# Forward pass of stacked gated FFNs, mixed attention and state-space mixers

A Trainium2 kernel in Tile, and a series of changes to it. Each change is traced through the code, then its result is given.

The kernel runs the twelve phases of `ALL` over one sequence of 256 rows, held in SBUF as the two tiles of `self.X` with 1024 columns each. `Weights` loads each weight block into one of three `raw` slots, and ScalarE and VectorE split it into a rounded part `wH` and a remainder `wL`, which `mm3` multiplies in three TensorE passes accumulated in PSUM. `plan` queues the blocks of all phases, and `next` asserts that the key asked for is the next one in that queue. Generators such as `diff` and `stick` are woven into the projections, because `step`, called each time a weight tile is taken, advances them at a set rate. The scheduler derives the semaphores from the reads and writes of tiles and hands a slot on only after every accessor of the earlier tile; the table preload and the last sigmoids are ordered explicitly.

## The inputs

The reference program's inputs, by name, type and shape:

~~~text
x: float32 [1, 256, 1024]
ffn1_norm: float32 [2, 1024]
ffn1_w_gate: float32 [2, 1024, 2816]
ffn1_w_up: float32 [2, 1024, 2816]
ffn1_w_down: float32 [2, 2816, 1024]
mix_norm: float32 [2, 1024]
w_in: float32 [2, 1024, 6944]
q_norm: float32 [2, 256]
w_uq: float32 [2, 256, 576]
kv_norm: float32 [2, 128]
w_ukv: float32 [2, 128, 768]
w_br_mla: float32 [2, 384, 1024]
w_br_moba: float32 [2, 384, 1024]
w_br_dil: float32 [2, 256, 1024]
w_out: float32 [2, 1024, 1024]
ffn2_norm: float32 [2, 1024]
ffn2_w_gate: float32 [2, 1024, 2816]
ffn2_w_up: float32 [2, 1024, 2816]
ffn2_w_down: float32 [2, 2816, 1024]
final_norm: float32 [1024]
ffn1_w_in_2: float32 [2, 1024, 5632]
ffn1_w_out_2: float32 [2, 2816, 1024]
ln1_g_2: float32 [2, 1024]
ln1_b_2: float32 [2, 1024]
w_mix_in_2: float32 [2, 1024, 11792]
gate_bias_2: float32 [2, 3, 1024]
diff_lambda_2: float32 [2, 4, 64]
diff_subln_g_2: float32 [2, 128]
ssm_conv_w_2: float32 [2, 4, 1536]
ssm_conv_b_2: float32 [2, 1536]
ssm_dt_bias_2: float32 [2, 16]
ssm_A_log_2: float32 [2, 16]
ssm_D_2: float32 [2, 16]
ssm_norm_g_2: float32 [2, 1024]
w_branch_2: float32 [2, 3, 1024, 1024]
w_mix_out_2: float32 [2, 1024, 1024]
ln2_g_2: float32 [2, 1024]
ln2_b_2: float32 [2, 1024]
ffn2_w_in_2: float32 [2, 1024, 5632]
ffn2_w_out_2: float32 [2, 2816, 1024]
ln3_g_2: float32 [2, 1024]
ln3_b_2: float32 [2, 1024]
~~~

## The kernel

This version passes the check below. Parts that the changes do not touch are left out, as marked.

~~~python
import itertools
import math
from collections import deque
from contextlib import ExitStack
import numpy as np
import concourse.bass as bass
import concourse.tile as tile
from concourse import mybir
F32 = mybir.dt.float32
F32R = mybir.dt.float32r
I32 = mybir.dt.int32
AF = mybir.ActivationFunctionType
OP = mybir.AluOpType
AX = mybir.AxisListType
S, D, FF = 256, 1024, 2816
KD = D // 128
NCHK = FF // 256
BIG = 1e30
ROOT2 = (2 * 2) ** 0.25
SLOPES = [float(np.float32(2.0) ** np.float32(-8.0 * (i + 1) / 18)) for i in range(18)]
EXPLN = "natural_log_exp_and_others"
def constants():
# ... lines 23 to 41 left out
    def table(f):
        d = np.concatenate([p[:, None] - p[None], p[:, None] + 128 - q[None]], 1)
        qq = np.concatenate([np.broadcast_to(p[:, None], (128, 128)),
                             np.broadcast_to(p[:, None] + 128, (128, 256))], 1)
        ok, val = f(d, qq - d, qq)
        return np.where(ok, val, -BIG)
    m1 = {
        "mla": table(lambda d, k, qq: (d >= 0, 0.0 * d)),
        "moba": table(lambda d, k, qq: (d >= 0, -1.0 * d)),
        "dil0": table(lambda d, k, qq: ((d >= 0) & (d <= 128), -1.0 * d)),
        "dil1": table(lambda d, k, qq: ((d >= 0) & (d % 4 == 0), -1.0 * d)),
        "dil2": table(lambda d, k, qq: ((d >= 0) & (d % 16 == 0), -1.0 * d)),
    }
    same = (p[:, None] // 64) == (p[None] // 64)
    zt = np.concatenate([np.where(p[:, None] < q[None], 0, -BIG),
                         np.where(p[:, None] < p[None], 0, -BIG)], 1)
    m2 = {
        "diff": table(lambda d, k, qq: (k // 64 <= qq // 64, 0.0 * d)),
        "upto": (p[:, None] <= p[None]) & same,
        "after": (p[:, None] > p[None]) & same,
        "chunk0": np.broadcast_to(p[:, None] < 64, (128, 128)),
        "chunk1": np.broadcast_to(p[:, None] >= 64, (128, 128)),
        "from": p[:, None] >= p[None],
        "ones": np.ones((128, 128)),
        "strict": zt,
    }
    res = {}
    for name, parts in (("glob", glob), ("m1", m1), ("m2", m2)):
        at, o = {}, 0
        for k, v in parts.items():
            at[k] = (o, v.shape[1])
            o += v.shape[1]
        res[name] = (np.ascontiguousarray(np.concatenate([np.asarray(v, np.float32) for v in parts.values()], 1)), at)
    return res
CONST = constants()
class Sub:
    def __init__(self, key, H, L):
        self.key, self.H, self.L = key, H, L
        self.nk, self.ncol = H.shape[1], H.shape[2]
class Weights:
    RAW, HL, JOB = 3, 6, 512
    def __init__(self, tc, ctx):
        self.nc, self.tc = tc.nc, tc
        self.raw = ctx.enter_context(tc.tile_pool(name="raw", bufs=self.RAW))
        self.hl = ctx.enter_context(tc.tile_pool(name="hl", bufs=self.HL))
        self.todo, self.ready = deque(), deque()
        self.fence, self.fenced = (), 0
        self.side, self.rate, self.owed = None, 0.0, 0.0
    def weave(self, side, rate):
        self.side, self.rate, self.owed = side, rate, 0.0
    def finish(self):
        if self.side is not None:
            for _ in self.side:
                pass
        self.side = None
    def step(self):
        self.owed += self.rate
        while self.side is not None and self.owed >= 1.0:
            self.owed -= 1.0
            try:
                next(self.side)
            except StopIteration:
                self.side = None
    def plan(self, key, ap, ks):
        self.todo += [(key, ap, ks, j) for j in range(ap.shape[1] // ks)]
    def make(self, pool):
        key, ap, ks, j = self.todo.popleft()
        _, nk, ncol = ap.shape
        if j == 0:
            self.cur = self.raw.tile([128, 2048], F32, name="raw")
            self.nc.sync.dma_start(self.cur[:, :nk * ncol].rearrange("p (k c) -> p k c", k=nk), ap)
        n = ks * ncol
        H = pool.tile([128, 1024], F32R, name="wH")
        L = pool.tile([128, 1024], F32R, name="wL")
        with ExitStack() as es:
# ... lines 117 to 120 left out
            for lo in range(0, n, self.JOB):
                hi = min(n, lo + self.JOB)
                raw = self.cur[:, j * n + lo:j * n + hi]
                self.nc.scalar.copy(H[:, lo:hi], raw)
                self.nc.vector.tensor_sub(L[:, lo:hi], raw, H[:, lo:hi].bitcast(F32))
        return Sub(key, *(x[:, :n].rearrange("p (k c) -> p k c", k=ks) for x in (H, L)))
    def prefetch(self, n):
        for _ in range(n):
            if self.todo:
                self.ready.append(self.make(self.hl))
    def next(self, key, pool=None):
        self.step()
        s = self.ready.popleft() if self.ready else self.make(pool or self.hl)
        assert s.key == key, (s.key, key)
        return s
class K:
    def __init__(self, ctx, tc, T, out, phases):
        nc = self.nc = tc.nc
        self.tc, self.T, self.out, self.phases = tc, T, out, phases
        self.V, self.A, self.P = nc.vector, nc.scalar, nc.tensor
        self.gp = ctx.enter_context(tc.tile_pool(name="glob", bufs=1))
        self.small = ctx.enter_context(tc.tile_pool(name="small", bufs=6))
        self.mp = ctx.enter_context(tc.tile_pool(name="mps", bufs=4, space=bass.MemoryType.PSUM))
        self.sp = ctx.enter_context(tc.tile_pool(name="sps", bufs=4, space=bass.MemoryType.PSUM))
        self.X = [self.gp.tile([128, D], F32, name=f"X{t}") for t in range(2)]
        self.XN = [self.gp.tile([128, D], F32, name=f"XN{t}") for t in range(2)]
        self.XH = self.gp.tile([128, KD, S], F32R, name="XH")
        self.XL = self.gp.tile([128, KD, S], F32R, name="XL")
        self.G = self.gp.tile([128, D], F32, name="gain")
        self.B = self.gp.tile([128, D], F32, name="shift")
        self.load_x(0)
        self.cg = self.load_const(self.gp, "glob")[0]
        self.ident = self.cg["ident"]
        self.W = Weights(tc, ctx)
        for ph, l in phases:
            for key, ap, ks in getattr(self, "plan_" + ph)(l):
                n = ap.shape[1]
                if not self.W.todo and ks < n:
                    self.W.plan(key, ap[:, :n // 2, :], ks)
                    ap = ap[:, n // 2:, :]
                self.W.plan(key, ap, ks)
    def load_x(self, t):
        self.nc.sync.dma_start(self.X[t], self.T["x"][0, 128 * t:128 * t + 128, :])
    def load_const(self, pool, name):
        arr, at = CONST[name]
        t = pool.tile([128, arr.shape[1]], F32, name="c_" + name)
        self.nc.sync.dma_start(t, self.T["c_" + name])
        return {k: t[:, o:o + n] for k, (o, n) in at.items()}, at
    def bcast(self, dst, src):
        n = dst.shape[1]
        self.nc.sync.dma_start(dst, bass.AP(tensor=src.tensor, offset=src.offset, ap=[[0, 128], [1, n]]))
    def m(self):
        return self.mp.tile([128, 512], F32, name="m")
    def s(self):
        return self.sp.tile([128, 512], F32, name="s")
    def mm3(self, out, aH, aL, bH, bL, first, last):
        self.P.matmul(out, aH, bH, start=first, stop=False)
        self.P.matmul(out, aH, bL, start=False, stop=False)
        self.P.matmul(out, aL, bH, start=False, stop=last)
    def split(self, H, L, src):
        a = self.A.copy(H, src)
        return a, self.V.tensor_sub(L, src, H.bitcast(F32))
    def rstd(self, vh, n=1):
        V = self.V
        y = self.small.tile([128, n], F32, name="nw_y")
        w = self.small.tile([128, n], F32, name="nw_w")
# ... lines 187 to 195 left out
    def norm_vec(self, t, acc, coef, kind):
        V, A = self.V, self.A
        X, XN = self.X[t], self.XN[t]
        if kind.startswith("rms"):
            ss = self.small.tile([128, 2], F32, name="ss")
            for n in range(2):
                h = slice(512 * n, 512 * n + 512)
                if acc is not None:
                    V.scalar_tensor_tensor(X[:, h], acc[n], coef, X[:, h], op0=OP.mult, op1=OP.add)
                A.activation(XN[:, h], X[:, h], AF.Square, scale=(0.5 / D) ** 0.5, accum_out=ss[:, n:n + 1])
            vh = self.small.tile([128, 1], F32, name="vh")
            V.scalar_tensor_tensor(vh, ss[:, 0:1], 0.5e-6, ss[:, 1:2], op0=OP.add, op1=OP.add)
            r = self.rstd(vh)
            for n in range(2):
                h = slice(512 * n, 512 * n + 512)
                V.scalar_tensor_tensor(XN[:, h], X[:, h], r, self.G[:, h], op0=OP.mult, op1=OP.mult)
            if kind == "rms_final":
                A.mul(X, XN, ROOT2)
        else:
            st = self.small.tile([128, 2, 6], F32, name="bst")
            mv = self.small.tile([128, 2], F32, name="bmv")
            for n in range(2):
                h = slice(512 * n, 512 * n + 512)
                V.scalar_tensor_tensor(X[:, h], acc[n], coef, X[:, h], op0=OP.mult, op1=OP.add)
                V.bn_stats(st[:, n, :], X[:, h])
            V.bn_aggr(mv, st)
            vh = self.small.tile([128, 1], F32, name="vh")
            V.tensor_scalar(vh, mv[:, 1:2], 0.5, 0.5e-5, op0=OP.mult, op1=OP.add)
            r = self.rstd(vh)
            for n in range(2):
                h = slice(512 * n, 512 * n + 512)
                V.scalar_tensor_tensor(XN[:, h], X[:, h], mv[:, 0:1], self.G[:, h], op0=OP.subtract, op1=OP.mult)
                V.scalar_tensor_tensor(XN[:, h], XN[:, h], r, self.B[:, h], op0=OP.mult, op1=OP.add)
            if kind == "ln":
                A.mul(X, XN, ROOT2)
            else:
                self.nc.sync.dma_start(self.out[0, 128 * t:128 * t + 128, :], XN)
    def norm_pe(self, t):
        for n in range(2):
            ps = self.s()
            for j in range(4):
                k = 4 * n + j
                self.P.transpose(ps[:, 128 * j:128 * j + 128], self.XN[t][:, 128 * k:128 * k + 128], self.ident)
            ts = slice(128 * t, 128 * t + 128)
            last = self.split(self.XH[:, 4 * n:4 * n + 4, ts], self.XL[:, 4 * n:4 * n + 4, ts],
                              ps.rearrange("p (k c) -> p k c", k=4))
        return last
    def x(self, k, t):
        ts = slice(128 * t, 128 * t + 128)
        return self.XH[:, k, ts], self.XL[:, k, ts]
    def load_norm(self, i):
        g, b = self.norms[i][1:]
        self.bcast(self.G, g)
        if b is not None:
            self.bcast(self.B, b)
    def tail(self, units, i, coef):
        kind = self.norms[i][0]
        self.W.prefetch(4)
        for t in range(2):
            for f in units(t):
                f()
            self.norm_vec(t, self.acc[t], coef, kind)
            if t == 0 and kind != "ln_out":
                self.norm_pe(t)
    def carry(self):
        self.W.fence = self.norm_pe(1)
        self.W.fenced = 4
    def ffn_aps(self, ph, l):
        T = self.T
        if ph in ("f1", "f2"):
            n = "ffn1" if ph == "f1" else "ffn2"
            return T[n + "_w_gate"][l], T[n + "_w_up"][l], T[n + "_w_down"][l]
        n = "ffn1" if ph == "g1" else "ffn2"
        w = T[n + "_w_in_2"][l]
        return w[:, :FF], w[:, FF:], T[n + "_w_out_2"][l]
    def plan_ffn(self, ph, l):
        g, u, d = self.ffn_aps(ph, l)
        g, u, d = (w.rearrange("(k p) c -> p k c", p=128) for w in (g, u, d))
        p = []
        for c in range(NCHK):
            p.append(("G", g[:, :, 256 * c:256 * c + 256], 4))
            p.append(("U", u[:, :, 256 * c:256 * c + 256], 4))
            if c:
                p.append(("D", d[:, 2 * c - 2:2 * c, :], 1))
        p.append(("D", d[:, 2 * NCHK - 2:, :], 1))
        return p
    def plan_f1(self, l): return self.plan_ffn("f1", l)
    def plan_f2(self, l): return self.plan_ffn("f2", l)
    def plan_g1(self, l): return self.plan_ffn("g1", l)
    def plan_g2(self, l): return self.plan_ffn("g2", l)
    def ffn(self, i, l):
        W, A, V = self.W, self.A, self.V
        es = ExitStack()
        hp = es.enter_context(self.tc.tile_pool(name="ffn", bufs=3))
        tp = es.enter_context(self.tc.tile_pool(name="tail", bufs=4))
        HT = {}
        def hidden(ps):
            sl = hp.tile([128, 256], F32, name="sl")
            A.activation(sl, ps[:, :256], AF.Silu)
            V.tensor_mul(sl, sl, ps[:, 256:])
            return sl
        def hbuf(c):
            HT[c] = (hp.tile([128, 2, S], F32R, name="hH"), hp.tile([128, 2, S], F32R, name="hL"))
# ... lines 299 to 320 left out
        def down(c, w, f, t, n):
            ts = slice(128 * t, 128 * t + 128)
            ns = slice(512 * n, 512 * n + 512)
            self.mm3(self.acc[t][n], HT[c][0][:, f, ts], HT[c][1][:, f, ts], w.H[:, 0, ns], w.L[:, 0, ns],
                     c == 0 and f == 0, c == NCHK - 1 and f == 1)
# ... lines 326 to 349 left out
        def units(t):
            jn = [(j, n) for n in range(2) for j in range(4)]
            return [lambda j=j, n=n: down(NCHK - 2 + j // 2, ws[j], j % 2, t, n) for j, n in jn]
        self.tail(units, i, 0.5)
        es.close()
    def att_scores(self, wp, q, k, tab, slope, tag="P", nm=None):
# ... lines 356 to 358 left out
        P = wp.tile([128, 384], F32, name=tag)
        if nm is None:
            nm = self.small.tile([128, 4], F32, name="nm", bufs=12)
# ... lines 362 to 365 left out
    def att_T(self, wp, P):
        ps = self.s()
        for b in range(3):
            self.P.transpose(ps[:, 128 * b:128 * b + 128], P[:, 128 * b:128 * b + 128], self.ident)
        PT = wp.tile([128, 384], F32, name="PT")
        self.A.copy(PT, ps[:, :384])
        return PT
    def att_pv(self, o, PT, v, first=True, last=True):
        self.P.matmul(o, v[0], PT[:, :256], start=first, stop=False)
        self.P.matmul(o[:, 128:], v[1], PT[:, 256:384], start=False, stop=last)
    def heads(self, wp, heads, OT):
        for j, (q, k, v, tab, slope) in enumerate(heads):
            P, nm = self.att_scores(wp, q, k, tab, slope)
            r = self.small.tile([128, 2], F32, name="rden")
# ... lines 380 to 382 left out
            PT = self.att_T(wp, P)
# ... lines 384 to 390 left out
    def dilated(self, wp, heads, OT):
        V, A = self.V, self.A
        for j in range(4):
            nms = self.small.tile([128, 3, 4], F32, name="nm3", bufs=2)
# ... lines 395 to 398 left out
            mn = self.small.tile([128, 2], F32, name="mn")
            V.tensor_tensor(mn, nms[:, 0, :2], nms[:, 1, :2], op=OP.min)
            V.tensor_tensor(mn, mn, nms[:, 2, :2], op=OP.min)
            w = self.small.tile([128, 3, 2], F32, name="wg", bufs=2)
            V.tensor_sub(w, mn[:, None, :].to_broadcast([128, 3, 2]), nms[:, :, :2])
            A.activation(w, w, AF.Exp)
            d = self.small.tile([128, 3, 2], F32, name="dg", bufs=2)
# ... lines 406 to 413 left out
            for g in range(3):
                P = Ps[g]
# ... lines 416 to 418 left out
            if j % 2:
                c = OT[2] + j // 2
                self.split(OT[0][:, c, :], OT[1][:, c, :], o[:, :256])
    def project_T(self, key, n, evac):
        for j in range(n):
            ps = [self.m() for _ in range(2)]
            for a in range(2):
                w = self.W.next(key)
                for f in range(2):
                    for kk in range(4):
                        k = 4 * a + kk
                        fs = slice(128 * f, 128 * f + 128)
                        self.mm3(ps[f][:, :S], w.H[:, kk, fs], w.L[:, kk, fs], self.XH[:, k, :], self.XL[:, k, :],
                                 k == 0, k == 7)
            for f in range(2):
                evac(2 * j + f, ps[f][:, :S])
    def project(self, key, nsub, evac, tiles_first=False):
        ps = [self.m(), self.m()]
        if tiles_first:
            ws = [self.W.next(key) for _ in range(nsub)]
            for t in range(2):
                for a in range(nsub):
                    if t == 0 and a == nsub - 1:
                        self.carry()
                    self.project_part(ps[t], ws[a], a, t)
                evac(t, ps[t][:, :ws[0].ncol])
            return
        for a in range(nsub):
            w = self.W.next(key)
            for t in range(2):
                self.project_part(ps[t], w, a, t)
        for t in range(2):
            evac(t, ps[t][:, :w.ncol])
    def project_part(self, ps, w, a, t):
        for kk in range(w.nk):
            k = w.nk * a + kk
            self.mm3(ps[:, :w.ncol], *self.x(k, t), w.H[:, kk, :], w.L[:, kk, :], k == 0, k == KD - 1)
    def project_out(self, i, key):
        W = self.W
        self.acc = [[self.m(), self.m()] for _ in range(2)]
        ws = [W.next(key) for _ in range(4)]
        def one(t, k, n, w):
            ns = slice(512 * n, 512 * n + 512)
            self.mm3(self.acc[t][n], *self.x(k, t), w.H[:, 0, ns], w.L[:, 0, ns], k == 0, k == KD - 1)
        for t in range(2):
            for k in range(4):
                for n in range(2):
                    one(t, k, n, ws[k])
        self.load_norm(i)
        es = ExitStack()
        tp = es.enter_context(self.tc.tile_pool(name="tail", bufs=4))
        ws = [W.next(key, tp) for _ in range(4)]
        self.tail(lambda t: [lambda k=k, n=n: one(t, 4 + k, n, ws[k]) for n in range(2) for k in range(4)], i, 1.0)
        es.close()
    def branch(self, key, OT, c0, rows, bank, last, gate, merged):
        W, V = self.W, self.V
        acc = [[bank(), bank()] for _ in range(2)]
        def one(t, r, n, w):
            ts, ns = slice(128 * t, 128 * t + 128), slice(512 * n, 512 * n + 512)
            self.mm3(acc[t][n], OT[0][:, c0 + r, ts], OT[1][:, c0 + r, ts], w.H[:, 0, ns], w.L[:, 0, ns],
                     r == 0, r == rows - 1)
        def fold(t, n):
            ns = slice(512 * n, 512 * n + 512)
            if merged is gate:
                V.tensor_mul(gate[t][:, ns], gate[t][:, ns], acc[t][n])
            else:
                V.tensor_mul(gate[t][:, ns], gate[t][:, ns], acc[t][n])
                out = self.XN[t] if last else merged[t]
                V.tensor_add(out[:, ns], merged[t][:, ns], gate[t][:, ns])
# ... lines 488 to 505 left out
    def plan_m1(self, l):
        T = self.T
# ... lines 508 to 536 left out
    def mix1(self, i, l):
        T, W, A, V = self.T, self.W, self.A, self.V
        es = ExitStack()
        pool = es.enter_context(self.tc.tile_pool(name="m1", bufs=1))
        wp = es.enter_context(self.tc.tile_pool(name="m1w", bufs=4))
        tab = self.load_const(pool, "m1")[0]
        OH = pool.tile([128, 8, S], F32R, name="OH")
        OL = pool.tile([128, 8, S], F32R, name="OL")
        mT = pool.tile([128, 6, S], F32, name="mT")
        mv = [pool.tile([128, 384], F32, name=f"mv{t}") for t in range(2)]
        dT = pool.tile([128, 12, S], F32, name="dT")
        dv = [pool.tile([128, 768], F32, name=f"dv{t}") for t in range(2)]
        les = ExitStack()
        lp = les.enter_context(self.tc.tile_pool(name="mla", bufs=1))
        ng = lp.tile([128, 384], F32, name="ng")
# ... lines 552 to 554 left out
        cH = lp.tile([128, 3, S], F32R, name="cH")
        cL = lp.tile([128, 3, S], F32R, name="cL")
        qT = lp.tile([96, 6, S], F32, name="qT")
        kT = lp.tile([96, 6, S], F32, name="kT")
        lv = [lp.tile([128, 384], F32, name=f"lv{t}") for t in range(2)]
        qn = [lp.tile([128, 6, 96], F32, name=f"qn{t}") for t in range(2)]
        kn = [self.XN[t][:, 416:992].rearrange("p (h c) -> p h c", h=6) for t in range(2)]
        rt = lp.tile([128, 2, 6, 16], F32, name="rt")
        def rope(dst, src, t, n):
            cs = self.cg[f"rope1_{t}"]
            cos = cs[:, None, 0:16].to_broadcast([128, n, 16])
# ... lines 566 to 572 left out
            V.tensor_add(dst[:, :, 16:32], dst[:, :, 16:32], b)
        def evac_c(t, ps):
            A.copy(c[t], ps)
        def ranks():
            for t in range(2):
                ss = self.small.tile([128, 2], F32, name="ss")
# ... lines 579 to 607 left out
        def evac_scaled(dst, q, col):
            def f(j, ps):
                if j < q:
                    A.activation(dst[:, j, :], ps, AF.Copy, scale=self.cg["qs"][:, col + j:col + j + 1])
                else:
                    A.copy(dst[:, j, :], ps)
            return f
# ... lines 615 to 635 left out
        def pair(T_, j0, h):
            b = 64 * (h % 2)
            return T_[b:b + 64, j0 + h // 2, :]
        def cols(v, h):
            return [v[t][:, 64 * h:64 * h + 64] for t in range(2)]
        mla_T()
        self.heads(wp, [(qT[:, h, :], kT[:, h, :], cols(lv, h), tab["mla"], 1.0) for h in range(6)], (OH, OL, 0))
        self.heads(wp, [(pair(mT, 0, h), pair(mT, 3, h), cols(mv, h), tab["moba"], SLOPES[12 + h]) for h in range(6)], (OH, OL, 3))
        self.project_T("DT", 6, evac_scaled(dT, 6, 3))
        for n in range(2):
            self.project("DV", 4, lambda t, ps, n=n: A.copy(dv[t][:, 384 * n:384 * n + 384], ps))
        les.close()
        gp = es.enter_context(self.tc.tile_pool(name="m1g", bufs=1))
        gate = [[gp.tile([128, D], F32, name=f"g{b}{t}") for t in range(2)] for b in range(3)]
        self.dilated(wp, [[(pair(dT, 0, 4 * g + j), pair(dT, 6, 4 * g + j), cols(dv, 4 * g + j), tab[f"dil{g}"], SLOPES[4 * g + j])
                                    for g in range(3)] for j in range(4)], (OH, OL, 6))
        for n in range(6):
            b, h = n // 2, n % 2
            self.project("GT", 4, lambda t, ps: A.copy(gate[b][t][:, 512 * h:512 * h + 512], ps))
        for b in range(3):
            for t in range(2):
                A.activation(gate[b][t], gate[b][t], AF.Sigmoid)
        self.branch("BR", (OH, OL), 0, 3, self.s, False, gate[0], gate[0])
        self.branch("BR", (OH, OL), 3, 3, self.m, False, gate[1], gate[0])
        self.branch("BR", (OH, OL), 6, 2, self.s, True, gate[2], gate[0])
        es.close()
        self.project_out(i, "WO")
    SEG = {"qa": 0, "ka": 1024, "va": 2048, "z": 3072, "xbc": 4096, "dt": 5632, "qc": 5648, "kc": 6672, "vc": 7696, "g": 8720}
    STICK, STICK_RATE = ("V0", "Q0", "Q1", "V1", "Q2", "Q3"), 0.7
    def plan_m2(self, l):
        T = self.T
        w = T["w_mix_in_2"][l].rearrange("(k p) c -> p k c", p=128)
        sg = self.SEG
        def nat(key, c0, n):
            return [(key, w[:, 4 * a:4 * a + 4, c0 + 512 * j:c0 + 512 * j + 512], 2) for j in range(n) for a in range(2)]
        def tr(key, c0, n):
            return [(key, w[:, :, c0 + 256 * j:c0 + 256 * j + 256], 4) for j in range(n)]
        def br(r):
            b = T["w_branch_2"][l][r].rearrange("(k p) c -> p k c", p=128)
            return [("BR", b[:, 2 * a:2 * a + 2, :], 1) for a in range(4)]
        o = T["w_mix_out_2"][l].rearrange("(k p) c -> p k c", p=128)
        return (nat("Z", sg["z"], 2) + tr("XBC", sg["xbc"], 6) + [("DT", w[:, :, sg["dt"]:sg["dt"] + 16], 8)]
                + nat("QA", sg["qa"], 2) + nat("KA", sg["ka"], 2) + nat("VA", sg["va"], 2)
                + nat("GT", sg["g"] + 1024, 2) + br(1) + nat("GT", sg["g"], 2) + br(0)
                + [x for c in self.STICK for x in (
                    nat("VC", sg["vc"] + 512 * int(c[1]), 1) if c[0] == "V" else
                    tr("QC", sg["qc"] + 256 * int(c[1]), 1) + tr("KC", sg["kc"] + 256 * int(c[1]), 1))]
                + nat("GT", sg["g"] + 2048, 2) + br(2)
                + [("WO", o[:, 2 * a:2 * a + 2, :], 1) for a in range(4)])
    def mix2(self, i, l):
        T, W, A, V, P = self.T, self.W, self.A, self.V, self.P
        lam_init = 0.8 - 0.6 * math.exp(-0.3 * l)
        es = ExitStack()
        pool = es.enter_context(self.tc.tile_pool(name="m2", bufs=1))
        tab = self.load_const(pool, "m2")[0]
        OH = pool.tile([128, 8, S], F32R, name="OH")
        OL = pool.tile([128, 8, S], F32R, name="OL")
        des = ExitStack()
        dp = des.enter_context(self.tc.tile_pool(name="m2d", bufs=1))
        qaT = dp.tile([128, 8, S], F32, name="qaT")
        kaT = dp.tile([128, 8, S], F32, name="kaT")
        va = [dp.tile([128, 1024], F32, name=f"va{t}") for t in range(2)]
        ses = ExitStack()
        mp = ses.enter_context(self.tc.tile_pool(name="m2s", bufs=1))
        mw = ses.enter_context(self.tc.tile_pool(name="m2sw", bufs=2))
        bc = mp.tile([128, 4, S], F32, name="bc")
        cv = [qaT[:, j, :] if j < 8 else bc[:, j - 8, :] for j in range(12)]
        xs = self.XN
        Bn = [mp.tile([128, 2, 128], F32, name=f"Bn{t}") for t in range(2)]
        z = [mp.tile([128, 1024], F32, name=f"z{t}") for t in range(2)]
        dtT = kaT[:16, 0:4, :]
        dta = [mp.tile([128, 2, 16], F32, name=f"dta{t}") for t in range(2)]
        dpar = mp.tile([16, 2], F32, name="dpar")
        Dbc = mp.tile([128, 16], F32, name="Dbc")
        ngb = mp.tile([128, 1024], F32, name="ngb")
# ... lines 711 to 715 left out
        def evac_z(n):
            def f(t, ps):
                A.activation(z[t][:, 512 * n:512 * n + 512], ps, AF.Silu)
            return f
        def evac_x(j, ps):
            A.activation(cv[j], ps, AF.Identity, bias=cpar[:, j, 4:5], scale=cpar[:, j, 3:4])
            for w in (2, 1, 0):
                o = 3 - w
                V.scalar_tensor_tensor(cv[j][:, o:], ps[:, :S - o], cpar[:, j, w:w + 1], cv[j][:, o:], op0=OP.mult, op1=OP.add)
            A.activation(cv[j], cv[j], AF.Silu)
            if j % 2:
                x_T(j - 1)
        def x_T(j):
            if j >= 10:
                return
            ps = self.s()
            for t in range(2):
                for a in range(2):
                    P.transpose(ps[:, 256 * t + 128 * a:256 * t + 128 * a + 128], cv[j + a][:, 128 * t:128 * t + 128], self.ident)
            for t in range(2):
                dst = xs[t][:, 128 * j:128 * j + 256] if j < 8 else Bn[t].rearrange("p g c -> p (g c)")
                A.copy(dst, ps[:, 256 * t:256 * t + 256])
# ... lines 738 to 762 left out
        def ssd():
            Hs = None
            for t in range(2):
# ... lines 766 to 773 left out
                dec = mw.tile([128, 4, 16], F32, name="dec")
                A.activation(dec, ps[:, :64].rearrange("p (a h) -> p a h", a=4), AF.Exp)
                cbm = mw.tile([128, 2, 128], F32, name="cbm", bufs=1)
                V.tensor_mul(cbm, cb[:, :256].rearrange("p (g c) -> p g c", g=2), tab["upto"][:, None, :].to_broadcast([128, 2, 128]))
                xdt = mw.tile([128, 16, 64], F32, name="xdt", bufs=1)
                x3 = xs[t].rearrange("p (h c) -> p h c", h=16)
                V.tensor_mul(xdt, x3, dt[:, :, None].to_broadcast([128, 16, 64]))
                xde = mw.tile([128, 16, 64], F32, name="xde", bufs=1)
                V.tensor_mul(xde, xdt, dec[:, 0, :, None].to_broadcast([128, 16, 64]))
                ss = self.small.tile([128, 2], F32, name="ss")
                yield
                for g in range(2):
# ... lines 786 to 789 left out
                    for q in range(2):
                        h0 = 8 * g + 4 * q
                        Ah = mw.tile([128, 4, 128], F32, name="Ah")
# ... lines 793 to 810 left out
                    if t == 0:
                        H1 = mw.tile([128, 8, 64], F32, name=f"H{g}")
                        V.tensor_copy(H1, st[0].rearrange("p (h c) -> p h c", h=8))
                        H[g] = H1
                    else:
                        P.matmul(yo[:64, :], cv[10 + g][:, 128:192], H[g].rearrange("p h c -> p (h c)"), start=True, stop=True)
                        H1 = mw.tile([128, 8, 64], F32, name=f"H{g}")
# ... lines 818 to 826 left out
                    if t == 0:
                        H2 = mw.tile([128, 8, 64], F32, name=f"H{g}")
# ... lines 829 to 853 left out
        H = {}
        def rope_T(nat, dst, n, t):
# ... lines 856 to 859 left out
            tmp = mw.tile([128, 2, 8, 8], F32, name="rt2")
# ... lines 861 to 872 left out
        def evac_qk(dst, n, scale):
            def f(t, ps):
                nat = mw.tile([128, 512], F32, name="nat", bufs=2)
                A.mul(nat, ps, scale)
                rope_T(nat, dst, n, t)
            return f
        def diff(On, sq, lam):
            for j in range(8):
# ... lines 881 to 883 left out
                r = self.small.tile([128, 4], F32, name="rd")
# ... lines 885 to 890 left out
                PT = self.att_T(wp, P0)
# ... lines 892 to 896 left out
                for t in range(2):
                    A.activation(On[t][:, hs], o[:, 128 * t:128 * t + 128], AF.Square, accum_out=sq[:, t, j:j + 1])
                    A.copy(On[t][:, hs], o[:, 128 * t:128 * t + 128])
                yield
            s2 = sq.rearrange("p t h -> p (t h)")
            V.tensor_scalar(s2, s2, 0.5 / 128, 0.5e-5, op0=OP.mult, op1=OP.add)
            r = self.rstd(s2, 16)
            for t in range(2):
                for h in range(8):
                    hs = slice(128 * h, 128 * h + 128)
                    V.tensor_scalar(On[t][:, hs], On[t][:, hs], r[:, 8 * t + h:8 * t + h + 1], None, op0=OP.mult)
        def diff_T(On, lng):
            for t in range(2):
                for n in range(2):
                    ps = self.s()
                    for k in range(4):
                        hs = slice(512 * n + 128 * k, 512 * n + 128 * k + 128)
                        P.transpose(ps[:, 128 * k:128 * k + 128], On[t][:, hs], self.ident)
                    ts = slice(128 * t, 128 * t + 128)
                    p3 = ps.rearrange("p (k c) -> p k c", k=4)
                    oh, ol = OH[:, 4 * n:4 * n + 4, ts], OL[:, 4 * n:4 * n + 4, ts]
                    A.activation(oh, p3, AF.Copy, scale=lng)
                    V.scalar_tensor_tensor(ol, p3, lng, oh.bitcast(F32), op0=OP.mult, op1=OP.subtract)
        def stick(wk, qcT, kcT, vc):
            for j in range(16):
                b = 64 * (j % 2)
                q, k = qcT[b:b + 64, j // 2, :], kcT[b:b + 64, j // 2, :]
                ps = self.s()
                P.matmul(ps[:, :256], k[:, :128], q, start=True, stop=True)
                P.matmul(ps[:, 256:384], k[:, 128:], q[:, 128:], start=True, stop=True)
                zm = wk.tile([128, 384], F32, name="zm", bufs=4)
                V.tensor_add(zm, ps[:, :384], tab["strict"])
                sp = wk.tile([128, 384], F32, name="sp", bufs=3)
                A.activation(sp, zm, AF.Abs)
                A.activation(sp, sp, AF.Exp, scale=-1.0)
                A.activation(sp, sp, AF.Ln, bias=1.0)
                V.scalar_tensor_tensor(sp, zm, 0.0, sp, op0=OP.max, op1=OP.add)
                cs = self.s()
                P.matmul(cs[:, :256], tab["from"], sp[:, :256], start=True, stop=False)
                P.matmul(cs[:, 128:256], tab["ones"], sp[:, 256:], start=False, stop=True)
                P.matmul(cs[:, 256:384], tab["from"], sp[:, 256:], start=True, stop=True)
                V.tensor_sub(zm, zm, cs[:, :384])
                self.last_exp = A.activation(zm, zm, AF.Exp)
                if j % 2 == 0:
                    o = self.s()
                self.att_pv(o[b:b + 64, :256], zm, [vc[t][:, 64 * j:64 * j + 64] for t in range(2)])
                if j % 2:
                    self.split(OH[:, j // 2, :], OL[:, j // 2, :], o[:, :256])
                yield
        def evac_dt(ps):
            A.activation(dtT[:, 0, :], ps, AF.Identity, bias=dpar[:, 0:1])
        self.bcast(ngb, T["ssm_norm_g_2"][l])
        self.project("Z", 4, evac_z(0), True)
        self.project("Z", 4, evac_z(1))
        self.project_T("XBC", 6, evac_x)
        w = W.next("DT")
        ps = self.m()
# ... lines 954 to 958 left out
        for n in range(2):
            self.project("QA", 4, evac_qk(qaT, n, 0.125))
        for n in range(2):
            self.project("KA", 4, evac_qk(kaT, n, 1.0))
        for n in range(2):
            self.project("VA", 4, lambda t, ps: A.copy(va[t][:, 512 * n:512 * n + 512], ps))
        W.finish()
        ses.close()
        aes = ExitStack()
        ap_ = aes.enter_context(self.tc.tile_pool(name="m2a", bufs=1))
        bias = ap_.tile([128, 1024], F32, name="gb")
        gate = [[ap_.tile([128, D], F32, name=f"g{b}{t}") for t in range(2)] for b in range(2)]
        On = self.XN
        sq = ap_.tile([128, 2, 8], F32, name="sq")
        lng = ap_.tile([128, 1], F32, name="lng")
# ... lines 974 to 976 left out
        def gates(b, dst):
            self.bcast(bias, T["gate_bias_2"][l][b])
            for n in range(2):
                ns = slice(512 * n, 512 * n + 512)
                self.project("GT", 4, lambda t, ps: V.tensor_add(dst[t][:, ns], ps, bias[:, ns]))
            for t in range(2):
                A.activation(dst[t], dst[t], AF.Sigmoid)
        wes = ExitStack()
        wp = wes.enter_context(self.tc.tile_pool(name="m2w", bufs=3))
        W.weave(diff(On, sq, self.lam[:, l:l + 1]), 0.5)
        gates(1, gate[0])
        self.branch("BR", (OH, OL), 0, 8, self.m, False, gate[0], gate[0])
        W.finish()
        diff_T(On, lng)
        gates(0, gate[1])
        self.branch("BR", (OH, OL), 0, 8, self.m, False, gate[1], gate[0])
        wes.close()
        ck = ExitStack()
        cp = ck.enter_context(self.tc.tile_pool(name="m2c", bufs=1))
        qcT = cp.tile([128, 8, S], F32, name="qcT")
        kcT = qaT
        vc = va
        def evac_c(dst, j0, scale):
            def f(j, ps):
                A.mul(dst[:, j0 + j, :], ps, scale)
            return f
        self.tc.keep_in_program_order(A.preload_act_table_set(EXPLN))
        sticks = stick(cp, qcT, kcT, vc)
        done, heads = "", 0
        for c in self.STICK:
            j = int(c[1])
            if c[0] == "V":
                self.project("VC", 4, lambda t, ps: A.copy(vc[t][:, 512 * j:512 * j + 512], ps))
            else:
                self.project_T("QC", 1, evac_c(qcT, 2 * j, 0.125))
                self.project_T("KC", 1, evac_c(kcT, 2 * j, 1.0))
            done += c
            n = 4 * min(done.count("Q"), 2 * done.count("V"))
            W.side = itertools.chain(*([W.side] if W.side else []), itertools.islice(sticks, n - heads))
            W.rate, heads = self.STICK_RATE, n
        self.bcast(bias, T["gate_bias_2"][l][2])
        for n in range(2):
            ns = slice(512 * n, 512 * n + 512)
            self.project("GT", 4, lambda t, ps: V.tensor_add(gate[1][t][:, ns], ps, bias[:, ns]))
        W.finish()
        with self.tc.issue_after(self.last_exp.ins):
            for t in range(2):
                A.activation(gate[1][t], gate[1][t], AF.Sigmoid)
        self.branch("BR", (OH, OL), 0, 8, self.s, True, gate[1], gate[0])
        ck.close()
        aes.close()
# ... lines 1028 to 1030 left out
    def second_consts(self):
        T, P, V, A = self.T, self.P, self.V, self.A
        with self.tc.tile_pool(name="pre", bufs=1) as pp:
            rows = pp.tile([10, 1536], F32, name="rows")
            for l in range(2):
                self.nc.sync.dma_start(rows[5 * l:5 * l + 4, :], T["ssm_conv_w_2"][l])
                self.nc.sync.dma_start(rows[5 * l + 4:5 * l + 5, :], T["ssm_conv_b_2"][l:l + 1, :])
            lr = pp.tile([128, 2, 4, 64], F32, name="lr")
            src = T["diff_lambda_2"]
            self.nc.sync.dma_start(lr, bass.AP(tensor=src.tensor, offset=src.offset, ap=[[0, 128], [1, 512]]))
            cc = self.gp.tile([128, 12, 10], F32, name="conv")
            ps = self.s()
            for j in range(12):
                P.transpose(ps[:, 10 * j:10 * j + 10], rows[:, 128 * j:128 * j + 128], self.ident[:10, :10])
            V.tensor_copy(cc, ps[:, :120].rearrange("p (j c) -> p j c", j=12))
            self.conv = [cc[:, :, 0:5], cc[:, :, 5:10]]
            self.lam = self.gp.tile([128, 2], F32, name="lam")
            d = pp.tile([128, 4, 64], F32, name="ld")
            s4 = pp.tile([128, 4], F32, name="ls")
            for l in range(2):
                for m in range(2):
                    V.tensor_mul(d[:, 2 * l + m, :], lr[:, l, 2 * m, :], lr[:, l, 2 * m + 1, :])
            V.tensor_reduce(s4, d, axis=AX.X, op=OP.add)
            A.activation(s4, s4, AF.Exp)
            for l in range(2):
                init = 0.8 - 0.6 * math.exp(-0.3 * l)
                V.scalar_tensor_tensor(self.lam[:, l:l + 1], s4[:, 2 * l + 1:2 * l + 2], -init, s4[:, 2 * l:2 * l + 1],
                                       op0=OP.add, op1=OP.subtract)
    def build(self):
        T = self.T
        names = {"f1": ("mix_norm", None), "m1": ("ffn2_norm", None), "f2": None,
                 "g1": ("ln1_g_2", "ln1_b_2"), "m2": ("ln2_g_2", "ln2_b_2"), "g2": ("ln3_g_2", "ln3_b_2")}
        self.norms = []
        for i, (ph, l) in enumerate(self.phases):
            last = i == len(self.phases) - 1
            if ph in ("f1", "m1"):
                n = ("rms", T[names[ph][0]][l], None)
            elif ph == "f2":
                n = ("rms", T["ffn1_norm"][1], None) if l == 0 else ("rms_final", T["final_norm"], None)
            else:
                n = ("ln_out" if last else "ln", T[names[ph][0]][l], T[names[ph][1]][l])
            self.norms.append(n)
        first = {"f1": "ffn1_norm", "m1": "mix_norm", "f2": "ffn2_norm"}
        ph, l = self.phases[0]
        self.bcast(self.G, T[first[ph] if ph in first else "ffn1_norm"][l if ph in first else 0])
        for t in range(2):
            if t == 1:
                self.load_x(1)
            self.W.prefetch(2)
            self.norm_vec(t, None, 1.0, "rms")
            if t == 0:
                self.norm_pe(t)
            if ph not in first:
                self.A.mul(self.X[t], self.XN[t], ROOT2)
        for i, (ph, l) in enumerate(self.phases):
            if ph[0] in "gm" and ph != "m1" and not hasattr(self, "conv"):
                self.second_consts()
            {"f": self.ffn, "g": self.ffn, "m1": self.mix1, "m2": self.mix2}[ph if ph[0] == "m" else ph[0]](i, l)
        if self.norms[-1][0] != "ln_out":
            for t in range(2):
                src = self.X if self.norms[-1][0] == "rms" else self.XN
                self.nc.sync.dma_start(self.out[0, 128 * t:128 * t + 128, :], src[t])
ALL = [(p, l) for l in range(2) for p in ("f1", "m1", "f2")] + [(p, l) for l in range(2) for p in ("g1", "m2", "g2")]
def body(tc, T, out, phases=ALL):
    with ExitStack() as ctx:
        K(ctx, tc, T, out, phases).build()
_INS = [
    "x", "ffn1_norm", "ffn1_w_gate", "ffn1_w_up", "ffn1_w_down", "mix_norm", "w_in", "q_norm",
    "w_uq", "kv_norm", "w_ukv", "w_br_mla", "w_br_moba", "w_br_dil", "w_out", "ffn2_norm",
    "ffn2_w_gate", "ffn2_w_up", "ffn2_w_down", "final_norm", "ffn1_w_in_2", "ffn1_w_out_2", "ln1_g_2",
    "ln1_b_2", "w_mix_in_2", "gate_bias_2", "diff_lambda_2", "diff_subln_g_2", "ssm_conv_w_2",
    "ssm_conv_b_2", "ssm_dt_bias_2", "ssm_A_log_2", "ssm_D_2", "ssm_norm_g_2", "w_branch_2",
    "w_mix_out_2", "ln2_g_2", "ln2_b_2", "ffn2_w_in_2", "ffn2_w_out_2", "ln3_g_2", "ln3_b_2",
]
def kernel(**inputs):
    import concourse.bacc as bacc
    from concourse.bass_utils import run_bass_kernel_spmd
    nc = bacc.Bacc("TRN2", target_bir_lowering=False, num_devices=1)
    given = {name: np.ascontiguousarray(inputs[name]) for name in _INS}
    given.update({"c_" + k: v[0] for k, v in CONST.items()})
    arrays, T = {}, {}
    for name, a in given.items():
        arrays[f"in_{name}_dram"] = a
        T[name] = nc.dram_tensor(f"in_{name}_dram", a.shape, mybir.dt.from_np(a.dtype), kind="ExternalInput").ap()
    out = nc.dram_tensor("out_0_dram", (1, S, D), F32, kind="ExternalOutput").ap()
# ... lines 1116 to 1120 left out
~~~

## The check

Each version is built for the chip and then run in the instruction-level simulator with its race detector on. The run must end, and the outputs must be finite and agree with the reference within bounds. A version can fail by a data race (a PSUM bank conflict among them), a semaphore race, a deadlock, NaN or inf, wrong values, a read of memory that it has not written, or a refusal by the build. The simulator fills memory that was never written with NaN and refuses most reads of bytes that still belong to an earlier tile. Tile gives a tile its slot at its first write; tiles of one tag take their slots in the order in which the code first writes them, while other ready work may be reordered; a deadlock over slots is found when the kernel is built.

## Change 1, to the kernel above

~~~diff
--- before.py
+++ after.py
@@ -661,7 +661,6 @@
         es.close()
         self.project_out(i, "WO")
     SEG = {"qa": 0, "ka": 1024, "va": 2048, "z": 3072, "xbc": 4096, "dt": 5632, "qc": 5648, "kc": 6672, "vc": 7696, "g": 8720}
-    STICK, STICK_RATE = ("V0", "Q0", "Q1", "V1", "Q2", "Q3"), 0.7
     def plan_m2(self, l):
         T = self.T
         w = T["w_mix_in_2"][l].rearrange("(k p) c -> p k c", p=128)
@@ -677,9 +676,8 @@
         return (nat("Z", sg["z"], 2) + tr("XBC", sg["xbc"], 6) + [("DT", w[:, :, sg["dt"]:sg["dt"] + 16], 8)]
                 + nat("QA", sg["qa"], 2) + nat("KA", sg["ka"], 2) + nat("VA", sg["va"], 2)
                 + nat("GT", sg["g"] + 1024, 2) + br(1) + nat("GT", sg["g"], 2) + br(0)
-                + [x for c in self.STICK for x in (
-                    nat("VC", sg["vc"] + 512 * int(c[1]), 1) if c[0] == "V" else
-                    tr("QC", sg["qc"] + 256 * int(c[1]), 1) + tr("KC", sg["kc"] + 256 * int(c[1]), 1))]
+                + nat("VC", sg["vc"], 2)
+                + [x for j in range(4) for x in tr("QC", sg["qc"] + 256 * j, 1) + tr("KC", sg["kc"] + 256 * j, 1)]
                 + nat("GT", sg["g"] + 2048, 2) + br(2)
                 + [("WO", o[:, 2 * a:2 * a + 2, :], 1) for a in range(4)])
     def mix2(self, i, l):
@@ -1000,20 +998,15 @@
             def f(j, ps):
                 A.mul(dst[:, j0 + j, :], ps, scale)
             return f
+        for n in range(2):
+            self.project("VC", 4, lambda t, ps: A.copy(vc[t][:, 512 * n:512 * n + 512], ps))
         self.tc.keep_in_program_order(A.preload_act_table_set(EXPLN))
         sticks = stick(cp, qcT, kcT, vc)
-        done, heads = "", 0
-        for c in self.STICK:
-            j = int(c[1])
-            if c[0] == "V":
-                self.project("VC", 4, lambda t, ps: A.copy(vc[t][:, 512 * j:512 * j + 512], ps))
-            else:
-                self.project_T("QC", 1, evac_c(qcT, 2 * j, 0.125))
-                self.project_T("KC", 1, evac_c(kcT, 2 * j, 1.0))
-            done += c
-            n = 4 * min(done.count("Q"), 2 * done.count("V"))
-            W.side = itertools.chain(*([W.side] if W.side else []), itertools.islice(sticks, n - heads))
-            W.rate, heads = self.STICK_RATE, n
+        for j in range(4):
+            self.project_T("QC", 1, evac_c(qcT, 2 * j, 0.125))
+            self.project_T("KC", 1, evac_c(kcT, 2 * j, 1.0))
+            W.side = itertools.chain(*([W.side] if W.side else []), itertools.islice(sticks, 4))
+            W.rate = 0.7
         self.bcast(bias, T["gate_bias_2"][l][2])
         for n in range(2):
             ns = slice(512 * n, 512 * n + 512)
@@ -1033,11 +1026,11 @@
         with self.tc.tile_pool(name="pre", bufs=1) as pp:
             rows = pp.tile([10, 1536], F32, name="rows")
             for l in range(2):
-                self.nc.sync.dma_start(rows[5 * l:5 * l + 4, :], T["ssm_conv_w_2"][l])
-                self.nc.sync.dma_start(rows[5 * l + 4:5 * l + 5, :], T["ssm_conv_b_2"][l:l + 1, :])
+                A.dma_start(rows[5 * l:5 * l + 4, :], T["ssm_conv_w_2"][l])
+                A.dma_start(rows[5 * l + 4:5 * l + 5, :], T["ssm_conv_b_2"][l:l + 1, :])
             lr = pp.tile([128, 2, 4, 64], F32, name="lr")
             src = T["diff_lambda_2"]
-            self.nc.sync.dma_start(lr, bass.AP(tensor=src.tensor, offset=src.offset, ap=[[0, 128], [1, 512]]))
+            A.dma_start(lr, bass.AP(tensor=src.tensor, offset=src.offset, ap=[[0, 128], [1, 512]]))
             cc = self.gp.tile([128, 12, 10], F32, name="conv")
             ps = self.s()
             for j in range(12):
~~~

The change projects both halves of `VC` first, follows each of four `QC`/`KC` pairs with four heads of `stick` at rate 0.7, and issues the loads in `second_consts` from `A`. Two things are to be checked: whether the order of keys in `plan_m2` equals the order in which `mix2` asks `W.next` for them, and whether each head of `stick` is traced after the writes of its `qcT`, `kcT` and `vc`.

`nat("VC", sg["vc"], 2)` lists four entries of four k-blocks with `ks` 2, so `plan` queues eight `VC` items. Each `tr(..., 1)` entry has eight k-blocks with `ks` 4 and gives two. After `br(0)` the queue is eight `VC`, then four times two `QC` and two `KC`, then eight `GT`. In `mix2` the two calls `project("VC", 4, ...)` take eight, each `project_T` with count 1 takes two, `QC` before `KC`, and the two `GT` projections take eight. Keys and columns agree, so the assert in `next` holds.

Both `VC` evacuations are traced before `sticks` is made, so all 1024 columns of `vc` are written. Pair `j` writes slices `2 * j` and `2 * j + 1` of `qcT` and `kcT`; only then does `itertools.islice(sticks, 4)` admit four more heads, and those read exactly these two slices. However much `owed` has gathered, `step` cannot draw past the chain. Four times four gives the 16 heads, and `W.finish()` draws the rest before `self.last_exp.ins` is used. In `second_consts` the issuing queue alone changes: the transposes and products that read `rows` and `lr` still wait for the loads to complete, and the bytes of `pre` that the loads wait for are freed by work traced before them.

Verdict: it passes the check.

Result: the version passed the check.

## Change 2, on top of change 1

~~~diff
--- before.py
+++ after.py
@@ -1065,11 +1065,10 @@
             self.norms.append(n)
         first = {"f1": "ffn1_norm", "m1": "mix_norm", "f2": "ffn2_norm"}
         ph, l = self.phases[0]
+        if any(p == "m2" for p, _ in self.phases):
+            self.second_consts()
         self.bcast(self.G, T[first[ph] if ph in first else "ffn1_norm"][l if ph in first else 0])
         for t in range(2):
-            if t == 1:
-                self.load_x(1)
-            self.W.prefetch(2)
             self.norm_vec(t, None, 1.0, "rms")
             if t == 0:
                 self.norm_pe(t)
~~~

The change calls `second_consts` in `build` ahead of the first norm when a phase is `m2`, and takes the calls `self.load_x(1)` and `self.W.prefetch(2)` out of the opening loop. Two things are to be checked: whether `second_consts` runs once and finds `self.ident` loaded when it transposes `rows`, and whether every tile of `self.X` is written before `norm_vec` reads it.

`second_consts` assigns `self.conv`, and the phase loop still calls it only under `not hasattr(self, "conv")`. `ALL` contains `m2`, so the new call runs and the later one does not. `self.ident` is a view of `c_glob`, whose load is traced in `__init__`, and `P.transpose` reads that tile, so it waits for the load. The first place holds.

`self.X` has two tiles. `__init__` calls `self.load_x(0)`, which fills `X[0]` with input rows 0 to 127. The call with index 1 stood in the opening loop and is gone. Ahead of the second trip come `second_consts`, the broadcast into `self.G`, `norm_vec(0, ...)` and `norm_pe(0)`, and these write other tiles.

In trip `t = 1` `acc` is `None`, so the update of `X[:, h]` is skipped and the first access is `A.activation(XN[:, h], X[:, h], AF.Square, ...)` on columns 0 to 511 of `X[1]`. It reads bytes that were never written. A chip would norm stale bytes in place of rows 128 to 255, so the harm is real there too.

Verdict: it reads memory that it has not written, or goes out of bounds.

Result: the version read memory that it had not written, or went out of bounds.

~~~text
RuntimeError: Attempt to read data for sbuf tensor X1_68 (id: 7) accessed memory that's uninitialized
~~~

## Change 3, on top of change 1

~~~diff
--- before.py
+++ after.py
@@ -142,6 +142,9 @@
         self.small = ctx.enter_context(tc.tile_pool(name="small", bufs=6))
         self.mp = ctx.enter_context(tc.tile_pool(name="mps", bufs=4, space=bass.MemoryType.PSUM))
         self.sp = ctx.enter_context(tc.tile_pool(name="sps", bufs=4, space=bass.MemoryType.PSUM))
+        cg, at = self.load_const(self.gp, "glob")
+        self.ident = cg["ident"]
+        self.cg = cg
         self.X = [self.gp.tile([128, D], F32, name=f"X{t}") for t in range(2)]
         self.XN = [self.gp.tile([128, D], F32, name=f"XN{t}") for t in range(2)]
         self.XH = self.gp.tile([128, KD, S], F32R, name="XH")
@@ -1065,19 +1068,16 @@
             self.norms.append(n)
         first = {"f1": "ffn1_norm", "m1": "mix_norm", "f2": "ffn2_norm"}
         ph, l = self.phases[0]
+        if any(p == "m2" for p, _ in self.phases):
+            self.second_consts()
         self.bcast(self.G, T[first[ph] if ph in first else "ffn1_norm"][l if ph in first else 0])
         for t in range(2):
-            if t == 1:
-                self.load_x(1)
-            self.W.prefetch(2)
             self.norm_vec(t, None, 1.0, "rms")
             if t == 0:
                 self.norm_pe(t)
             if ph not in first:
                 self.A.mul(self.X[t], self.XN[t], ROOT2)
         for i, (ph, l) in enumerate(self.phases):
-            if ph[0] in "gm" and ph != "m1" and not hasattr(self, "conv"):
-                self.second_consts()
             {"f": self.ffn, "g": self.ffn, "m1": self.mix1, "m2": self.mix2}[ph if ph[0] == "m" else ph[0]](i, l)
         if self.norms[-1][0] != "ln_out":
             for t in range(2):
~~~

The change adds a load of `glob` ahead of the `X` tiles, calls `second_consts` before the first norm, and removes `load_x(1)`, the opening `prefetch` and the later call of `second_consts`. Two things are to be checked: whether the two `c_glob` tiles can take the one slot of `gp` in turn with `ident` naming live bytes, and whether `X[1]` is written before `norm_vec` reads it.

`gp` has `bufs=1`, and both calls of `load_const(self.gp, "glob")` ask for a tile named `c_glob`. The first tile is written by its DMA. Its views go to `self.cg` and `self.ident`, but `__init__` assigns both again from the second load before any transpose is traced. The first tile thus has one accessor, its own load, and is released when that completes; the second tile then takes the slot. `second_consts` and every later user read views of the second tile, which stays live. The first place holds.

`self.load_x(0)` fills `self.X[0]`. The opening loop no longer calls `self.load_x(1)`, and what is traced ahead of trip `t = 1` is `second_consts`, the broadcast into `self.G`, `norm_vec(0, ...)` and `norm_pe(0)`, which write `conv`, `lam`, `XN[0]`, `XH`, `XL` and scratch.

In trip `t = 1` `acc` is `None`, so `AF.Square` over `X[:, h]` is the first access to `X[1]`, and it reads bytes without a writer. On a chip the second half of the sequence would come from stale bytes.

Verdict: it reads memory that it has not written, or goes out of bounds.

Result: the version read memory that it had not written, or went out of bounds.

~~~text
RuntimeError: Attempt to read data for sbuf tensor X1_70 (id: 8) accessed memory that's uninitialized
~~~

## Change 4, on top of change 1

~~~diff
--- before.py
+++ after.py
@@ -1026,11 +1026,11 @@
         with self.tc.tile_pool(name="pre", bufs=1) as pp:
             rows = pp.tile([10, 1536], F32, name="rows")
             for l in range(2):
-                A.dma_start(rows[5 * l:5 * l + 4, :], T["ssm_conv_w_2"][l])
-                A.dma_start(rows[5 * l + 4:5 * l + 5, :], T["ssm_conv_b_2"][l:l + 1, :])
+                self.nc.sync.dma_start(rows[5 * l:5 * l + 4, :], T["ssm_conv_w_2"][l])
+                self.nc.sync.dma_start(rows[5 * l + 4:5 * l + 5, :], T["ssm_conv_b_2"][l:l + 1, :])
             lr = pp.tile([128, 2, 4, 64], F32, name="lr")
             src = T["diff_lambda_2"]
-            A.dma_start(lr, bass.AP(tensor=src.tensor, offset=src.offset, ap=[[0, 128], [1, 512]]))
+            self.nc.sync.dma_start(lr, bass.AP(tensor=src.tensor, offset=src.offset, ap=[[0, 128], [1, 512]]))
             cc = self.gp.tile([128, 12, 10], F32, name="conv")
             ps = self.s()
             for j in range(12):
~~~

The change issues the loads of `rows` and `lr` in `second_consts` from `nc.sync` in place of `A`. Two things are to be checked: whether the transposes of `rows` and the products of `lr` wait until those loads have landed, and whether no load ahead of them on the `nc.sync` queue waits for a `raw` slot whose release depends on `conv` or `lam`.

`rows` is filled by four DMAs and `lr` by one, which broadcasts 512 values to 128 partitions. Each of the 12 transposes reads `rows[:, 128 * j:128 * j + 128]`, all ten partitions, and the `V.tensor_mul` lines read slices of `lr`. Every one of these reads overlaps bytes that a DMA writes in the same tile, so each waits for the completion of those loads. Changing the issuing queue does not change that there is a wait.

On `nc.sync` the loads of `make` wait for one of three `raw` slots. A slot is freed by `self.nc.scalar.copy` and `self.nc.vector.tensor_sub`, which need `wH` and `wL` slots freed by matmuls. `second_consts` runs under `not hasattr(self, "conv")`, so nothing traced earlier can read `conv` or `lam`, and those matmuls finish without them. A weight load traced later gets its slot only behind the release it waits for, so it cannot stand ahead of `rows` and wait for work behind `rows`. No circle closes.

Verdict: it passes the check.

Result: the version passed the check.
